# A change to a kernel

A Trainium2 kernel in raw Bass. Each change is traced through the code before it is run; then its result is given, and at the end why.

## The inputs

From the reference program:

~~~python
D_MODEL = 2048
BATCH = 1
SEQ = 256
DEPTH = 2
D_CONV = 512
D_HGRN = 768
D_RET = 768
D_MIX = D_CONV + D_HGRN + D_RET
CONV_WIDTH = 31
HGRN_HEAD_DIM = 128
HGRN_HEADS = D_HGRN // HGRN_HEAD_DIM
RET_HEAD_DIM = 128
RET_HEADS = D_RET // RET_HEAD_DIM
CHUNK = 64
D_FF = 4 * D_MODEL
ROPE_BASE = 10000.0
LN_EPS = 1e-5
DEEPNORM_ALPHA = (2.0 * DEPTH) ** 0.25
DEEPNORM_BETA = (8.0 * DEPTH) ** -0.25
SPLITS = (D_CONV, D_CONV,
          D_HGRN, D_HGRN, D_HGRN, D_HGRN,
          D_RET, D_RET, D_RET, D_RET)
D_IN = sum(SPLITS)
HEAD_DIM = 128
GRID_W = 64
NA_HEADS = 6
NA_WIN_H = 8
NA_WIN_W = 16
DN_HEADS = 6
DN_CONV = 5
DN_CHUNK = 64
MEM_HEADS = 4
MEM_LEN = 256
DIFF_HEADS = 6
DIFF_VDIM = 2 * HEAD_DIM
Q_BLOCK = 128
ROPE_THETA = 10000.0
EPS = 1e-6
N_EVEN = (DEPTH + 1) // 2
N_ODD = DEPTH // 2
NA_W = NA_HEADS * HEAD_DIM
DN_W = DN_HEADS * HEAD_DIM
MEM_W = MEM_HEADS * HEAD_DIM
DIFF_W = DIFF_HEADS * DIFF_VDIM
MIX_W = NA_W + DN_W + MEM_W
def setup_inputs(seed=0):
    out = dict(first_inputs(seed))
    for name, value in second_inputs(seed + 1).items():
        if name != "x":
            out[name + "_2"] = value
    return out
def setup_inputs(seed=0):
    import zlib
    import numpy as np
    out = dict(_drawn_inputs(seed))
    spreads = {}
    factors = {'b_dw': 5.812,
     'conv_ln_g': 8.0,
     'conv_ln_b': 8.0,
     'hgrn_lb': 8.0,
     'hgrn_norm_g': 8.0,
     'ret_gn_g': 8.0,
     'ret_gn_b': 8.0,
     'mem_norm_g_2': 8.0,
     'na_q_norm_2': 8.0,
     'na_k_norm_2': 8.0,
     'na_rpb_2': 8.0,
     'dn_dt_bias_2': 8.0,
     'dn_out_norm_2': 3.271,
     'e_mem_q_norm_2': 8.0,
     'e_mem_k_norm_2': 8.0,
     'df_q_norm_2': 7.211,
     'df_k_norm_2': 8.0,
     'df_subln_2': 12.714,
     'o_mem_q_norm_2': 8.0,
     'o_mem_k_norm_2': 8.0}
    for name, (base, spread) in spreads.items():
        noise = np.random.default_rng([zlib.crc32(name.encode()), seed]).standard_normal(out[name].shape)
        drawn = base * np.exp(spread * noise) if base else spread * noise
        out[name] = __import__('jax').numpy.asarray(drawn.astype(out[name].dtype))
    for name, factor in factors.items():
        out[name] = (out[name] * factor).astype(out[name].dtype)
    return out
~~~

## The kernel

This version passes the check below. Parts that the changes do not touch are left out, as marked.

~~~python
import math
import numpy as np
import concourse.bass as bass
from concourse import mybir
F32 = mybir.dt.float32
F32R = mybir.dt.float32r
I32 = mybir.dt.int32
ACT = mybir.ActivationFunctionType
ALU = mybir.AluOpType
AX_X = mybir.AxisListType.X
P = 128
SEQ = 256
TT = SEQ // P
D = 2048
KT = D // P
NC = 512
# ... lines 17 to 19 left out
HD = 128
HALF = HD // 2
HW = HEADS * HD
CONV_C = 512
CONV_W = 31
D_IN = 2 * CONV_C + 8 * HW
# ... lines 26 to 28 left out
BLOCKS = 8
KB = KT // BLOCKS
AHEAD = 6
class Count:
    def __init__(self, sem, made=0):
        self.sem = sem
        self.made = self.first = made
        self.seen = {}
    def up(self, n=1):
        self.made += n
        return self.sem, n
    def now(self):
        return self.sem, self.made
    def next(self, who, n=1):
        self.seen[who] = self.seen.get(who, self.first) + n
        return self.sem, self.seen[who]
# ... lines 45 to 77 left out
        "c_pairs": np.ascontiguousarray((lev + lev.transpose(2, 1, 0)).reshape(P, 7 * P)),
    }
def set_up(nc, dram, out):
    k = Core()
    k.nc, k.dram, k.out = nc, dram, out
    k.at = {}
    def sb(name, address, shape, dtype=F32):
        size = 4 * int(np.prod(shape[1:]))
        return nc.alloc_sbuf_tensor_at("sb_" + name, shape, dtype, offset=base + address)
    def small(name, shape, dtype=F32):
        at = k.small
        k.small += (4 * int(np.prod(shape[1:])) + 31) // 32 * 32
        assert k.small <= k.small_end, name
        return sb(name, at, shape, dtype)
    k.sb, k.sb_small = sb, small
    K = 1024
    base = k.base = 33 * 512
    k.raw = sb("raw", 0, [P, BLOCKS, KB, NC])
    k.w_lo = sb("w_lo", 0, [P, BLOCKS, KB, NC], F32R)
    k.w_hi = sb("w_hi", 32 * K, [P, BLOCKS, KB, NC], F32R)
    k.x = sb("x", 64 * K, [P, TT, D])
    k.a_hi = sb("a_hi", 80 * K, [P, KT, SEQ], F32R)
    k.a_lo = sb("a_lo", 96 * K, [P, KT, SEQ], F32R)
    k.scratch = 80 * K
    k.p0 = 112 * K
    k.proj = sb("proj", k.p0, [P, TT, D_IN])
    k.f_hi = sb("f_hi", k.p0, [P, KT, SEQ], F32R)
    k.f_lo = sb("f_lo", k.p0 + 16 * K, [P, KT, SEQ], F32R)
    k.relu = sb("relu", k.p0 + 32 * K, [P, 2, TT, NC])
    k.relu2 = sb("relu2", k.p0 + 40 * K, [P, 2, TT, NC])
    t0 = 168 * K
    k.square = sb("square", t0, [P, 4, P])
    k.ident, k.tri, k.tri_t, k.ones = (k.square[:, n, :] for n in range(4))
    k.small, k.small_end = t0 + 2 * K, t0 + 4 * K
    k.stats = small("stats", [P, TT, D // NC, 6])
    k.mv = small("mv", [P, TT, 2])
    k.rstd = small("rstd", [P, TT])
    k.eps = small("eps", [P, 2])
    k.warm = small("warm", [P, 1])
    k.mixer_small = k.small
    k.cos = sb("cos", t0 + 4 * K, [P, TT, HALF])
    k.sin = sb("sin", t0 + 4 * K + 512, [P, TT, HALF])
    k.inv_freq = sb("inv_freq", t0 + 33 * K, [P, HALF])
    k.turns = sb("turns", t0 + 33 * K + 256, [P, TT, HALF])
    k.pos_i = sb("pos_i", t0 + 33 * K + 768, [P, TT], I32)
    k.pos_f = sb("pos_f", t0 + 33 * K + 800, [P, TT])
    k.gain = sb("gain", t0 + 5 * K, [P, D])
    k.shift = sb("shift", t0 + 13 * K, [P, D])
    k.t1 = t0 + 5 * K
    k.t2 = t0 + 21 * K
    k.ps_unit = nc.alloc_psum_tensor("ps_unit", [P, 2, TT, NC], F32)
    k.ps = nc.alloc_psum_tensor("ps_mix", [P, 4, NC], F32)
    def count(*names):
        return (Count(nc.alloc_semaphore(name)) for name in names)
    def later(made, *earlier):
        for old in earlier:
            k.taken_over.append((old, made))
        return (Count(old.sem, made) for old in earlier)
    k.count, k.later, k.taken_over = count, later, []
    k.raw_ready = [nc.alloc_semaphore(f"raw_ready{j}") for j in range(BLOCKS)]
    k.hi_ready = nc.alloc_semaphore("hi_ready")
    k.lo_ready = nc.alloc_semaphore("lo_ready")
    k.block_done = nc.alloc_semaphore("block_done")
    k.evacuated = nc.alloc_semaphore("evacuated")
    k.block0 = dict.fromkeys(("sp", "act", "dve", "pe", "pool"), 0)
    k.relu2_ready = nc.alloc_semaphore("relu2_ready")
    k.f_turned = nc.alloc_semaphore("f_turned")
    k.f_lo_ready = nc.alloc_semaphore("f_lo_ready")
    k.f_hi_ready = nc.alloc_semaphore("f_hi_ready")
    k.stats_ready = nc.alloc_semaphore("stats_ready")
    k.stats_units = 0
    k.consts_in, k.x_in, k.row_in, k.eps_set, k.turn_source = count("consts_in", "x_in", "row_in", "eps_set", "turn_source")
    k.turned, k.turn_hi, k.turn_lo, k.pos_in, k.angles = count("turned", "turn_hi", "turn_lo", "pos_in", "angles")
    k.rotary, k.aggregated, k.root, k.normed, k.dve_step = count("rotary", "aggregated", "root", "normed", "dve_step")
    k.act_step, k.pool_step, k.stored = count("act_step", "pool_step", "stored")
    return k
def sp_units(sp, k, weights, units, column=0):
    first = k.block0["sp"]
    k.block0["sp"] += units * BLOCKS
# ... lines 157 to 162 stand in the diff
        sp.wait_ge(k.block_done, b0 + (s * BLOCKS + j + 1))
        sp.dma_start(k.raw[:, j], w[:, KB * j:KB * (j + 1), bass.ds(column, NC)]).then_inc(k.raw_ready[j], 16)
def act_split(act, k, b0, c):
    j = c % BLOCKS
    act.wait_ge(k.raw_ready[j], b0 * 2 + 16 * (c // BLOCKS + 1))
    k.nc.scalar.activation(k.w_hi[:, j], k.raw[:, j], ACT.Copy).then_inc(k.hi_ready, 1)
def dve_split(dve, k, b0, c):
    j = c % BLOCKS
    dve.wait_ge(k.hi_ready, b0 + (c + 1))
    k.nc.vector.tensor_tensor(k.w_lo[:, j], k.raw[:, j], k.w_hi[:, j].bitcast(F32), ALU.subtract).then_inc(k.lo_ready, 1)
def pe_block(pe, k, b0, c, hi, lo):
    s, j = c // BLOCKS % 2, c % BLOCKS
    if j == 0:
        pe.wait_ge(k.evacuated, b0 + (c + BLOCKS))
    pe.wait_ge(k.lo_ready, b0 + (c + 1))
    for n in range(KB):
        kt = KB * j + n
        for t in range(TT):
            tokens = slice(t * P, (t + 1) * P)
            acc = k.ps_unit[:, s, t, :]
            w_hi, w_lo = k.w_hi[:, j, n, :], k.w_lo[:, j, n, :]
            k.nc.tensor.matmul(acc, hi[:, kt, tokens], w_hi, start=kt == 0, stop=False)
            k.nc.tensor.matmul(acc, hi[:, kt, tokens], w_lo, start=False, stop=False)
            last = k.nc.tensor.matmul(acc, lo[:, kt, tokens], w_hi, start=False, stop=kt == KT - 1)
    last.then_inc(k.block_done, 1)
def pe_units(pe, k, units, tile=None):
    first = k.block0["pe"]
    k.block0["pe"] += units * BLOCKS
    pairs = units // 2
    if tile:
        pe_turn_start(pe, k, tile)
        for c in range(2 * BLOCKS):
            if c < BLOCKS:
                pe_turn_step(pe, k, tile, c)
            pe_block(pe, k, first, c, k.a_hi, k.a_lo)
        first += 2 * BLOCKS
        pairs -= 1
    if pairs:
        with pe.Fori(0, pairs) as i:
            for c in range(2 * BLOCKS):
                pe_block(pe, k, i * (2 * BLOCKS) + first, c, k.a_hi, k.a_lo)
def split_units(eng, k, who, split, units, take=None, last=False):
    first = k.block0[who]
    k.block0[who] += units * BLOCKS
    pairs = units // 2
    def pair(b0, i, ending):
        for s in range(2):
            for c in range(AHEAD, AHEAD + BLOCKS):
                if take and c == AHEAD + BLOCKS - 1:
                    take(b0, s, i)
                if not (ending and s == 1 and c >= BLOCKS):
                    split(eng, k, b0, s * BLOCKS + c)
    loops = pairs - 1 if last else pairs
    if loops:
        with eng.Fori(0, loops) as i:
            pair(i * (2 * BLOCKS) + first, i, False)
    if last:
        pair(first + loops * 2 * BLOCKS, loops, True)
def no_blocks(n):
    pass
class Meanwhile:
    def __init__(self, eng, k, who, block, units, take=None):
        self.eng, self.k, self.block, self.take = eng, k, block, take
        self.ahead = 0 if who == "pe" else AHEAD
        self.first = k.block0[who]
        k.block0[who] += units * BLOCKS
        self.done, self.blocks = 0, units * BLOCKS
# ... lines 230 to 245 left out
def wait_unit(eng, k, b0, s):
    eng.wait_ge(k.block_done, b0 + (s + 2) * BLOCKS)
def act_take_proj(act, k, column=0):
    def take(b0, s, i):
        wait_unit(act, k, b0, s)
        k.nc.scalar.activation(k.proj[:, :, bass.ds(i * (2 * NC) + (column + s * NC), NC)], k.ps_unit[:, s],
# ... lines 252 to 257 left out
def residual(dve, k, b0, u, chunk):
    wait_unit(dve, k, b0, u)
    cols = bass.ds(chunk * NC, NC)
    k.nc.vector.tensor_tensor(k.x[:, :, cols], k.x[:, :, cols], k.ps_unit[:, u % 2],
                              ALU.add).then_inc(k.evacuated, BLOCKS)
    dve.wait_ge(k.evacuated, b0 + (u + 3) * BLOCKS)
    for t in range(TT):
        last = k.nc.vector.bn_stats(k.stats[:, t, bass.ds(chunk, 1), :].rearrange("p c s -> p (c s)"), k.x[:, t, cols])
    last.then_inc(k.stats_ready, 1)
def pe_turn_bank(pe, k, tile, g):
    pe.wait_ge(*k.turn_source.next("pe"))
    if g >= 4:
        pe.wait_ge(*k.turn_lo.next("pe bank"))
    bank = k.ps[:, g % 4, :].rearrange("p (a s) -> p a s", a=KB)
    for n in range(KB):
        for t in range(TT):
            last = k.nc.tensor.transpose(bank[:, n, t * P:(t + 1) * P], tile(KB * g + n, t), k.ident)
# ... lines 275 to 287 left out
def act_turn_bank(act, k, g):
    act.wait_ge(*k.turned.next("act"))
    k.nc.scalar.activation(k.a_hi[:, KB * g:KB * (g + 1), :],
                           k.ps[:, g % 4, :].rearrange("p (a s) -> p a s", a=KB), ACT.Copy).then_inc(*k.turn_hi.up())
def act_turn(act, k):
    for g in range(BLOCKS):
        act_turn_bank(act, k, g)
def dve_turn_bank(dve, k, g):
    dve.wait_ge(*k.turn_hi.next("dve"))
    part = slice(KB * g, KB * (g + 1))
    k.nc.vector.tensor_tensor(k.a_lo[:, part, :], k.ps[:, g % 4, :].rearrange("p (a s) -> p a s", a=KB),
                              k.a_hi[:, part, :].bitcast(F32), ALU.subtract).then_inc(*k.turn_lo.up())
def dve_turn_behind(dve, k):
    def after(chunk):
        banks = range(2 * chunk - 2, 2 * chunk) if chunk else ()
        for g in (*banks, *((6, 7) if chunk == D // NC - 1 else ())):
            dve_turn_bank(dve, k, g)
    return after
def dve_turn(dve, k):
    for g in range(BLOCKS):
        dve_turn_bank(dve, k, g)
def pool_rows(pool, k, *rows):
    for row, to in zip(rows, (k.gain, k.shift)):
        pool.dma_start(to[:], row.partition_broadcast(P)).then_inc(*k.row_in.up(16))
def no_step(chunk):
    pass
def dve_layer_norm(dve, k, units, done, run=no_blocks, after=no_step):
# ... lines 315 to 322 left out
    v.reciprocal(k.rstd[:], k.rstd[:]).then_inc(*k.dve_step.up())
    dve.wait_ge(*k.row_in.next("dve", 32))
    dve.wait_ge(*k.dve_step.now())
    for c in range(D // NC):
        cols = slice(c * NC, (c + 1) * NC)
        for t in range(TT):
            last = v.scalar_tensor_tensor(k.x[:, t, cols], k.x[:, t, cols], k.mv[:, t, 0:1], k.gain[:, cols],
# ... lines 330 to 333 left out
        for t in range(TT):
            last = v.scalar_tensor_tensor(k.x[:, t, cols], k.x[:, t, cols], k.rstd[:, t:t + 1], k.shift[:, cols],
# ... lines 336 to 341 left out
def act_layer_norm(act, k):
    act_sqrt_table(k)
    act.wait_ge(*k.aggregated.next("act"))
    k.nc.scalar.activation(k.rstd[:], k.mv[:, :, 1], ACT.Sqrt, bias=k.eps[:, 0:1]).then_inc(*k.root.up())
# ... lines 346 to 349 left out
FF_GROUPS = D_FF // D
FF_UNITS = 2 * (D // NC)
def sp_feed_forward(sp, k, w1, w2):
    first = k.block0["sp"]
    k.block0["sp"] += FF_GROUPS * FF_UNITS * BLOCKS
    w2_groups = w2.rearrange("(q kt p) n -> p q kt n", kt=KT, p=P)
    w1_rows = w1.rearrange("(kt p) n -> p kt n", p=P)
    with sp.Fori(0, FF_GROUPS) as q:
        b0 = q * (FF_UNITS * BLOCKS) + first
        for u in range(FF_UNITS):
            for j in range(BLOCKS):
                rows = slice(KB * j, KB * (j + 1))
                if u < 4:
                    src = w1_rows[:, rows, bass.ds(q * D + u * NC, NC)]
                else:
                    src = w2_groups[:, bass.ds(q, 1), rows, (u - 4) * NC:(u - 3) * NC].rearrange("p q kt n -> p (q kt) n")
                sp.wait_ge(k.block_done, b0 + (u * BLOCKS + j + 1))
                sp.dma_start(k.raw[:, j], src).then_inc(k.raw_ready[j], 16)
def pe_feed_forward(pe, k, layer, tile, between=None):
    first = k.block0["pe"]
    k.block0["pe"] += FF_GROUPS * FF_UNITS * BLOCKS
    done = layer * FF_GROUPS * 4
    def turn(n, u):
        pe.wait_ge(k.relu2_ready, n + (u + 3))
        pe.wait_ge(k.f_lo_ready, n + (u + 1))
        for kt in range(4):
            bank = k.ps[:, 2 * (u % 2) + kt // 2, :].rearrange("p (a s) -> p a s", a=2)
            for t in range(TT):
                last = k.nc.tensor.transpose(bank[:, kt % 2, t * P:(t + 1) * P],
                                             k.relu2[:, u % 2, t, kt * P:(kt + 1) * P], k.ident)
# ... lines 380 to 406 left out
def act_feed_forward(act, k, layer, between=None):
    first = k.block0["act"]
    k.block0["act"] += FF_GROUPS * FF_UNITS * BLOCKS
    done = layer * FF_GROUPS * 4
    def group(q, between=None):
        b0 = q * (FF_UNITS * BLOCKS) + first
        n = q * 4 + done
        for u in range(FF_UNITS):
            for j in range(AHEAD, AHEAD + 4):
                act_split(act, k, b0, u * BLOCKS + j)
                if between:
                    between(u, j - AHEAD)
# ... lines 419 to 422 left out
            for j in range(AHEAD + 4, AHEAD + 8):
                act_split(act, k, b0, u * BLOCKS + j)
                if between:
                    between(u, j - AHEAD)
# ... lines 427 to 434 left out
def pool_feed_forward(pool, k, layer):
    first = k.block0["pool"]
    k.block0["pool"] += FF_GROUPS * FF_UNITS * BLOCKS
# ... lines 438 to 446 left out
def dve_feed_forward(dve, k, layer, between=None):
    first = k.block0["dve"]
    k.block0["dve"] += FF_GROUPS * FF_UNITS * BLOCKS
    done = layer * FF_GROUPS * 4
    def group(q, between=None):
        b0 = q * (FF_UNITS * BLOCKS) + first
        n = q * 4 + done
        for u in range(FF_UNITS):
            for j in range(AHEAD, AHEAD + 4):
                dve_split(dve, k, b0, u * BLOCKS + j)
                if between:
                    between(u, j - AHEAD)
            if 1 <= u <= 4:
                dve.wait_ge(k.f_hi_ready, n + u)
                part = slice(4 * (u - 1), 4 * u)
                k.nc.vector.tensor_tensor(k.f_lo[:, part, :], turned_unit(k, u - 1), k.f_hi[:, part, :].bitcast(F32),
                                          ALU.subtract).then_inc(k.f_lo_ready, 1)
            for j in range(AHEAD + 4, AHEAD + 8):
                if u >= 4 and j == AHEAD + 7:
                    residual(dve, k, b0, u, u - 4)
                dve_split(dve, k, b0, u * BLOCKS + j)
                if between:
                    between(u, j - AHEAD)
# ... lines 470 to 482 left out
def first_mix_tile(k):
    def tile(kt, t):
        at = P * kt if kt < 4 else HQ + P * (kt - 4) if kt < 10 else RQ + P * (kt - 10)
        return k.proj[:, t, at:at + P]
    return tile
def first_buffers(k):
# ... lines 489 to 511 left out
    k.mem = k.sb("mem", t2, [P, TT, D])
    k.mem_gain = k.sb("mem_gain", k.p0 + 48 * K, [P, D])
    k.mem_stats = k.sb_small("mem_stats", [P, TT, D // NC, 6])
# ... lines 515 to 524 left out
    count = k.count
    k.conv_pad, k.conv_gate, k.h_gate, k.h_qsilu, k.r_gate = count("conv_pad", "conv_gate", "h_gate", "h_qsilu", "r_gate")
    k.conv_weights, k.conv_gated, k.conv_turned, k.conv_back, k.conv_var = \
        count("conv_weights", "conv_gated", "conv_turned", "conv_back", "conv_var")
    k.conv_root, k.conv_linear, k.conv_done, k.h_fT, k.h_f_read = \
        count("conv_root", "conv_linear", "conv_done", "h_fT", "h_f_read")
    k.h_kx, k.h_key, k.h_qT, k.h_query, k.h_cumulated = count("h_kx", "h_key", "h_qT", "h_query", "h_cumulated")
    k.h_o, k.h_square, k.h_msq, k.h_root, k.h_gated = count("h_o", "h_square", "h_msq", "h_root", "h_gated")
    k.r_roped, k.r_rope_free, k.r_qT, k.r_q, k.r_kT = count("r_roped", "r_rope_free", "r_qT", "r_q", "r_kT")
    k.r_k, k.r_o, k.r_var, k.r_root, k.r_key_roped = count("r_k", "r_o", "r_var", "r_root", "r_key_roped")
    k.conv_tap, k.h_rel, k.h_decay, k.h_factors, k.h_scores = count("conv_tap", "h_rel", "h_decay", "h_factors", "h_scores")
    k.h_score_kept, k.r_scores, k.r_kept, k.conv_rows_in, k.conv_norm_in = \
        count("h_score_kept", "r_scores", "r_kept", "conv_rows_in", "conv_norm_in")
    k.h_gain_in, k.h_mask_in, k.r_rows_in, k.h_lb_in, k.h_softplus = \
        count("h_gain_in", "h_mask_in", "r_rows_in", "h_lb_in", "h_softplus")
    k.h_softplus2, k.h_delta, k.h_lb_log, k.h_lbT = count("h_softplus2", "h_delta", "h_lb_log", "h_lbT")
# ... lines 541 to 593 left out
        to = k.proj[:, t, CG:CG + (end - first) * P].rearrange("p (n i) -> p n i", n=end - first)
# ... lines 595 to 693 left out
def pe_hgrn(pe, k, l, run):
# ... lines 695 to 718 left out
    for t in range(TT):
        for h in range(HEADS):
            o = scores[:, t * HEADS + h, :]
            v = slice(HI + h * HD, HI + (h + 1) * HD)
# ... lines 723 to 923 left out
def pool_retention(pool, k, l):
# ... lines 925 to 927 left out
    pool.wait_ge(k.evacuated, 2 * BLOCKS + k.block0["pool"] + RV // NC * BLOCKS)
    pool_rotate(pool, k, RQ)
    pool.sem_inc(*k.r_roped.up())
    pool_rotate(pool, k, RK)
    pool.sem_inc(*k.r_key_roped.up())
# ... lines 933 to 936 left out
def pe_retention(pe, k, l, run):
# ... lines 938 to 966 left out
    pe.wait_ge(*run.evacuated((RG - HQ + NC - 1) // NC))
    o = k.ps[:, 0:3, :].rearrange("p b (a e) -> p (b a) e", a=4)
    for t in range(TT):
        for h in range(HEADS):
            v = slice(RV + h * HD, RV + (h + 1) * HD)
# ... lines 972 to 997 left out
def dve_retention(dve, k, l, run):
# ... lines 999 to 1031 left out
    dve.sem_inc(*k.turn_source.up(BLOCKS - HEADS // 2))
# ... lines 1033 to 1038 left out
    for p in range(HEADS // 2):
        y, gate = pairs_at(k.proj, RQ)(p), pairs_at(k.proj, RG)(p)
        v.tensor_tensor(y, y, gate, ALU.mult).then_inc(*k.turn_source.up())
# ... lines 1042 to 1046 left out
MW = MEM_HEADS * HD
# ... lines 1048 to 1060 left out
OQ, OK, OV, OG = (n * DIFF_W for n in range(4))
def second_buffers(k):
# ... lines 1063 to 1067 left out
    k.normed_x = k.sb("normed_x", k.p0, [P, TT, D])
# ... lines 1069 to 1137 left out
    count, later = k.count, k.later
    k.mem_in, k.gw_in, k.even_rows_in, k.dn_pairs_in = \
        count("mem_in", "gw_in", "even_rows_in", "dn_pairs_in")
    k.o_rows_in, k.dn_tv, k.dn_vs_kept, k.dn_s_done, k.dn_s_kept = \
        count("o_rows_in", "dn_tv", "dn_vs_kept", "dn_s_done", "dn_s_kept")
    k.dn_ks, k.dn_ks_kept, k.dn_qs_done, k.dn_qs_kept, k.dn_tv2 = \
        count("dn_ks", "dn_ks_kept", "dn_qs_done", "dn_qs_kept", "dn_tv2")
    k.dn_v2_kept, k.dn_o, k.dn_o_kept, k.dn_osq, k.dn_oms = count("dn_v2_kept", "dn_o", "dn_o_kept", "dn_osq", "dn_oms")
    k.dn_oroot, = count("dn_oroot")
# ... lines 1147 to 1150 left out
    k.na_bias_in, = count("na_bias_in")
# ... lines 1152 to 1160 left out
    k.dn_beta_done, k.dn_g_done, k.dn_cums, k.dn_cum_kept, k.dn_tri_g = \
        count("dn_beta_done", "dn_g_done", "dn_cums", "dn_cum_kept", "dn_tri_g")
    k.dn_row, k.dn_rel, k.dn_decay, k.dn_gate_gained, k.dn_kk = \
        count("dn_row", "dn_rel", "dn_decay", "dn_gate_gained", "dn_kk")
    k.dn_qk_kept, k.dn_off_ready, k.dn_m_done, k.dn_m_kept, k.dn_up_done = \
        count("dn_qk_kept", "dn_off_ready", "dn_m_done", "dn_m_kept", "dn_up_done")
    k.dn_up_kept, k.dn_rows_kept, k.dn_pad, k.dn_it_done, k.dn_it_kept = \
        count("dn_up_kept", "dn_rows_kept", "dn_pad", "dn_it_done", "dn_it_kept")
    k.dn_e, = count("dn_e")
# ... lines 1170 to 1176 left out
    k.d_o, k.d_sq, k.d_y, k.o_root = count("d_o", "d_sq", "d_y", "o_root")
    k.o_scaled, k.heads_rooted = count("o_scaled", "heads_rooted")
    return free
def act_rms(act, k, src, junk):
# ... lines 1181 to 1184 left out
    k.nc.scalar.activation(k.ss[:, :, 1], k.ss[:, :, 0], ACT.Sqrt, scale=1.0 / D, bias=k.eps[:, 1:2])\
# ... lines 1186 to 1201 left out
def dve_rms(dve, k, src, dst, gain, run=no_blocks, after=no_step):
# ... lines 1203 to 1206 left out
    for c in range(D // NC):
        cols = slice(c * NC, (c + 1) * NC)
        for t in range(TT):
            last = v.scalar_tensor_tensor(dst[:, t, cols], src[:, t, cols], k.ss[:, t, 1:2], gain[:, cols],
                                          ALU.mult, ALU.mult)
        last.then_inc(*k.turn_source.up(2))
        run(1)
        after(c)
def dve_memory(dve, k):
# ... lines 1216 to 1219 left out
    def between(u, j):
        c, t = divmod(j, TT)
        cols = slice(c * NC, (c + 1) * NC)
        if u == 1:
            if j == 0:
                dve.wait_ge(*k.mem_in.next("dve", 32))
            ins = v.bn_stats(k.mem_stats[:, t, c, :], k.mem[:, t, cols])
# ... lines 1227 to 1237 left out
        elif u == 4:
            ins = v.scalar_tensor_tensor(k.mem[:, t, cols], k.mem[:, t, cols], k.mem_root[:, t:t + 1], k.mem_gain[:, cols],
                                         ALU.mult, ALU.mult)
            if t == TT - 1:
                ins.then_inc(*k.turn_source.up(2))
        elif u == 5:
            dve_turn_bank(dve, k, j)
    return between
def act_memory(act, k):
    def between(u, j):
# ... lines 1248 to 1250 left out
        elif u == 5:
            act_turn_bank(act, k, j)
    return between
def pe_memory(pe, k):
    def tile(kt, t):
        return k.mem[:, t, kt * P:(kt + 1) * P]
# ... lines 1257 to 1260 left out
def pe_gate_columns(pe, k):
    pe.wait_ge(*k.gw_lo_ready.next("pe"))
    for t in range(TT):
        tokens = slice(t * P, (t + 1) * P)
        out = k.ps[:, t, 0:DN_GATES]
        for kt in range(KT):
            k.nc.tensor.matmul(out, k.a_hi[:, kt, tokens], k.gw_hi[:, kt, :], start=kt == 0, stop=False)
            k.nc.tensor.matmul(out, k.a_hi[:, kt, tokens], k.gw_lo[:, kt, :], start=False, stop=False)
            last = k.nc.tensor.matmul(out, k.a_lo[:, kt, tokens], k.gw_hi[:, kt, :], start=False, stop=kt == KT - 1)
# ... lines 1270 to 1280 left out
def act_take_columns(act, k, columns):
    def take(b0, s, i):
        wait_unit(act, k, b0, s)
        at = columns[2 * i + s]
        k.nc.scalar.activation(k.proj[:, :, at:at + NC], k.ps_unit[:, s], ACT.Copy).then_inc(k.evacuated, BLOCKS)
    return take
def act_take_memory(act, k):
    def take(b0, s, i):
        wait_unit(act, k, b0, s)
        k.nc.scalar.activation(k.kv[:, :, bass.ds(i * (2 * NC) + s * NC, NC)], k.ps_unit[:, s],
                               ACT.Copy).then_inc(k.evacuated, BLOCKS)
    return take
def pe_attention(pe, k, maps, arrays, run=no_blocks, apart=0):
    tensor = k.nc.tensor
    _, att_e, att_t = arrays
    def turn(n):
# ... lines 1297 to 1299 left out
        for t in range(TT):
            for kt in range(TT):
                last = tensor.transpose(k.ps[:, 2, kt * SEQ + t * P:kt * SEQ + (t + 1) * P],
                                        att_e[:, n % 2, t, kt * P:(kt + 1) * P], k.ident)
        last.then_inc(*k.at_t.up())
    def weigh(n):
# ... lines 1306 to 1309 left out
        for t in range(TT):
            for kt in range(TT):
                last = tensor.matmul(k.ps[:, 3, t * HD:(t + 1) * HD], att_t[:, n % 2, kt, t * P:(t + 1) * P], value(kt),
                                     start=kt == 0, stop=kt == TT - 1)
# ... lines 1314 to 1387 left out
def even_maps(k):
    def cols(buffer, at):
        return lambda t: buffer[:, t, at:at + HD]
    maps = [(k.na_t[:, h, :], k.na_t[:, HEADS + h, :], from_last_column(k.na_bias[:, h]),
             cols(k.proj, NV + h * HD), cols(k.proj, NG + h * HD), cols(k.proj, NQ + h * HD)) for h in range(HEADS)]
    m0 = 2 * HEADS
    return maps + [(k.na_t[:, m0 + h, :], k.na_t[:, m0 + MEM_HEADS + h, :], None,
                    cols(k.kv, MW + h * HD), cols(k.proj, MG + h * HD), cols(k.proj, MQ + h * HD))
# ... lines 1396 to 1399 left out
    for to, src in ((k.na_window[:], d["c_window"]), (k.gain_rows[0:1, :], d["na_q_norm_2"]),
                    (k.gain_rows[1:2, :], d["na_k_norm_2"]), (k.gain_rows[2:3, :], d["e_mem_q_norm_2"]),
                    (k.gain_rows[3:4, :], d["e_mem_k_norm_2"]),
                    (k.dn_rate[:], d["dn_a_log_2"].rearrange("a b c -> (a b c)").partition_broadcast(P)),
                    (k.dn_shift[:], d["dn_dt_bias_2"].rearrange("a b c -> (a b c)").partition_broadcast(P)),
                    (k.dn_norm[:], d["dn_out_norm_2"][0].partition_broadcast(P)), (k.dn_rows[:], d["dn_conv_w_2"][0])):
# ... lines 1406 to 1507 left out
def pe_even_inputs(pe, k, run):
# ... lines 1509 to 1528 left out
    for part in range(3):
# ... lines 1530 to 1533 left out
        if part == 0:
# ... lines 1535 to 1537 left out
            for t in range(TT):
                for at, n, square, gates in ((0, HEADS, k.tri, dirs(0)), (HEADS, HEADS, k.tri_t, dirs(1)),
                                             (DIRS, DIRS, k.ones, slice(0, DIRS))):
# ... lines 1541 to 1674 left out
def dirs(d):
    return slice(d * HEADS, (d + 1) * HEADS)
def late(d):
    return slice((1 - d) * P, (2 - d) * P)
# ... lines 1679 to 1702 left out
        to = k.proj[:, t, MG:MG + (end - first) * P].rearrange("p (n i) -> p n i", n=end - first)
# ... lines 1704 to 1760 left out
def pe_delta(pe, k):
# ... lines 1762 to 1771 left out
    for t in range(TT):
# ... lines 1773 to 1780 left out
        tokens = slice(t * P, (t + 1) * P)
        for x, which in ((0, 1), (2, 0)):
            for h in range(HEADS):
                last = tensor.matmul(key_products(k, t)[:, x + h // 4, h % 4 * P:(h % 4 + 1) * P], k.dn_t[:, 1, h, tokens],
                                     k.dn_t[:, which, h, tokens], start=True, stop=True)
# ... lines 1786 to 1790 left out
    def group(count, kept, g, left, right, turn=False):
# ... lines 1792 to 1801 left out
        last.then_inc(*count.up())
# ... lines 1803 to 1853 left out
def dve_delta(dve, k):
# ... lines 1855 to 1863 left out
        at = 2 * g % HEADS
# ... lines 1865 to 1903 left out
    def by_token(to, scale, tile, out=out):
# ... lines 1905 to 1940 left out
    ins.then_inc(*k.turn_source.up(BLOCKS))
def even_mix_tile(k):
    def tile(kt, t):
        at = NQ + P * kt if kt < HEADS else DG + P * (kt - HEADS) if kt < 2 * HEADS else MQ + P * (kt - 2 * HEADS)
# ... lines 1945 to 1948 left out
def odd_mem_maps(k):
    def cols(buffer, at):
        return lambda t: buffer[:, t, at:at + HD]
    return [(turned_head(k.proj, MQ, h), turned_head(k.kv, 2 * MW, h), None, cols(k.kv, 3 * MW + h * HD),
             cols(k.proj, MG + h * HD), cols(k.proj, MG + h * HD)) for h in range(MEM_HEADS)]
# ... lines 1954 to 1957 left out
    for to, src in ((k.o_rope[:], rope), (k.o_lam_rows[:], lam),
                    (k.o_gain[:, 0, :], d["df_q_norm_2"][0].partition_broadcast(P)),
                    (k.o_gain[:, 1, :], d["df_k_norm_2"][0].partition_broadcast(P)),
                    (k.o_gain[:, 2, :], d["o_mem_q_norm_2"][0].partition_broadcast(P)),
                    (k.o_gain[:, 3, :], d["o_mem_k_norm_2"][0].partition_broadcast(P)),
                    (k.o_subln[:], d["df_subln_2"][0].partition_broadcast(P))):
        pool.dma_start(to, src).then_inc(*k.o_rows_in.up(16))
def rotate_in_place(own, k, which, at, step, tiles=range(TT), run=no_blocks):
# ... lines 1966 to 1996 left out
def act_odd_attention(act, k, run):
# ... lines 1998 to 2055 left out
    for h in range(0, HEADS, 2):
        cols = k.proj[:, :, OG + h * 2 * HD:OG + (h + 2) * 2 * HD]
        a.activation(cols, cols, ACT.Silu).then_inc(*k.o_gate_done.up())
# ... lines 2059 to 2069 left out
def pe_odd_attention(pe, k, run):
# ... lines 2071 to 2085 left out
    for n in range(HEADS + 2):
# ... lines 2087 to 2095 left out
        if 1 <= n <= HEADS:
# ... lines 2097 to 2099 left out
            for t in range(TT):
                for kt in range(TT):
                    last = tensor.transpose(k.ps[:, 2, kt * SEQ + t * P:kt * SEQ + (t + 1) * P],
                                            k.att_e[:, (n - 1) % 2, t, kt * P:(kt + 1) * P], k.ident)
            last.then_inc(*k.d_t.up())
        if n >= 2:
# ... lines 2106 to 2111 left out
            for t in range(TT):
                for kt in range(TT):
                    last = tensor.matmul(k.ps[:, 3, t * 2 * HD:(t + 1) * 2 * HD], k.att_t[:, h % 2, kt, t * P:(t + 1) * P],
                                         k.proj[:, kt, OV + h * 2 * HD:OV + (h + 1) * 2 * HD], start=kt == 0, stop=kt == TT - 1)
# ... lines 2116 to 2119 left out
def dve_odd_attention(dve, k, run):
# ... lines 2121 to 2128 left out
    for which in range(2):
# ... lines 2130 to 2160 left out
    dve_divide(dve, k, SS_K, DIFF_MAPS)
    scale_heads(k, k.proj, OK, DIFF_MAPS, SS_K, 1).then_inc(*k.o_scaled.up())
    step(scale_heads(k, k.proj, OK, DIFF_MAPS, SS_K, 0))
    run(2)
    rotate_in_place(v, k, 1, OK, step, tiles=(0,), run=run).then_inc(*k.o_keys.up())
    run(71 - run.done)
    for n in range(HEADS + 2):
        run(2)
        if 1 <= n <= HEADS:
            m = 2 * (n - 1)
            e0, e1 = k.att_e[:, (n - 1) % 2], k.att_s[:, (n - 1) % 2]
            dve.wait_ge(*k.d_e.next("dve"))
            step(v.reciprocal(k.att_sum[:, m:m + 2, :], k.att_sum[:, m:m + 2, :]))
            step(v.tensor_scalar(k.att_sum[:, m + 1, :], k.att_sum[:, m + 1, :], k.lam[:, 2:3], None, ALU.mult))
            for t in range(TT):
                last = v.tensor_scalar(e1[:, t, :], e1[:, t, :], k.att_sum[:, m + 1, t:t + 1], None, ALU.mult)
            step(last)
            for t in range(TT):
                last = v.scalar_tensor_tensor(e0[:, t, :], e0[:, t, :], k.att_sum[:, m, t:t + 1], e1[:, t, :],
                                              ALU.mult, ALU.subtract)
            last.then_inc(*k.d_a.up())
        run(1)
        if n < HEADS:
            dve.wait_ge(*k.d_s.next("dve"))
            v.tensor_reduce(k.att_max[:, 2 * n:2 * n + 2, :], k.ps[:, 0:2, :].rearrange("p m (t s) -> p m t s", t=TT),
                            AX_X, ALU.max, negate=True).then_inc(*k.d_max.up())
        if n >= 2:
            h = n - 2
            dve.wait_ge(*k.d_sq.next("dve"))
            v.tensor_tensor(k.proj[:, :, OV + h * 2 * HD:OV + (h + 1) * 2 * HD], k.ps[:, 3, :].rearrange("p (t e) -> p t e", t=TT),
                            k.o_subln[:].unsqueeze(1).to_broadcast([P, TT, 2 * HD]), ALU.mult).then_inc(*k.d_y.up())
    dve.wait_ge(*k.o_root.next("dve"))
    step(v.reciprocal(k.o_ss[:], k.o_ss[:]))
    step(v.tensor_scalar(k.o_ss[:], k.o_ss[:], 1.0 - LAM_INIT, None, ALU.mult))
    run.rest()
    dve.wait_ge(*k.d_y.now())
    for h in range(HEADS):
        if h % 2 == 0:
            dve.wait_ge(*k.o_gate_done.next("dve"))
        cols = slice(h * 2 * HD, (h + 1) * 2 * HD)
        for t in range(TT):
            y, gate = k.proj[:, t, OV:OV + DIFF_W][:, cols], k.proj[:, t, OG:OG + DIFF_W][:, cols]
            last = v.scalar_tensor_tensor(y, y, k.o_ss[:, t, h:h + 1], gate, ALU.mult, ALU.mult)
        last.then_inc(*k.turn_source.up(1 + (BLOCKS - HEADS) * (h == HEADS - 1)))
def odd_mix_tile(k):
    def tile(kt, t):
        at = OV + P * kt if kt < DIFF_MAPS else MG + P * (kt - DIFF_MAPS)
        return k.proj[:, t, at:at + P]
    return tile
CONV_UNITS = 2 * CONV_C // NC
IN_UNITS, OUT_UNITS, MEM_UNITS = D_IN // NC, D // NC, 4 * MW // NC
ODD_UNITS = 4 * DIFF_W // NC
DELTA_UNITS = 4 * HW // NC
FIRST_SUMS = DEPTH * (OUT_UNITS + FF_GROUPS * OUT_UNITS)
EVEN_COLUMNS = [MQ, MG, 0, NC, 2 * NC, 5 * NC, 4 * NC, 3 * NC]
def x_tile(k):
    return lambda kt, t: k.x[:, t, kt * P:(kt + 1) * P]
def rows_tile(buffer):
    return lambda kt, t: buffer[:, t, kt * P:(kt + 1) * P]
def tokens(ap):
    return ap.rearrange("(t p) d -> p t d", p=P)
def two_blocks_kernel(nc, dram, out):
    k = set_up(nc, dram, out)
    first_buffers(k)
    second_buffers(k)
    d = dram
    with nc.Block() as block:
# ... lines 2228 to 2236 stand in the diff
            sp_units(sp, k, d["o_w_mem_kv_2"][0], MEM_UNITS // 2)
            sp_units(sp, k, d["e_w_in_2"][0], DELTA_UNITS, DQ)
            for at in EVEN_COLUMNS:
                sp_unit(sp, k, d["e_w_in_2"][0], 0, k.block0["sp"], 0, at if at < MQ else at + W_MEM - MQ)
                k.block0["sp"] += BLOCKS
            sp_units(sp, k, d["e_w_out_2"][0], OUT_UNITS)
            sp_units(sp, k, d["o_w_in_2"][0], IN_UNITS - ODD_UNITS, MQ)
            sp_units(sp, k, d["o_w_in_2"][0], ODD_UNITS)
            sp_units(sp, k, d["o_w_out_2"][0], OUT_UNITS)
            for c in range(OUT_UNITS):
                sp.wait_ge(k.stats_ready, FIRST_SUMS + OUT_UNITS + c + 1)
                cols = slice(c * NC, (c + 1) * NC)
                sp.dma_start(tokens(k.out[0])[:, :, cols], k.x[:, :, cols]).then_inc(*k.stored.up(16))
            sp.wait_ge(*k.stored.now())
        @block.gpsimd
        def _(pool):
            pool.sem_inc(k.relu2_ready, 2)
            nc.gpsimd.memset(k.eps[:, 0:1], LN_EPS)
            nc.gpsimd.memset(k.eps[:, 1:2], EPS).then_inc(*k.eps_set.up())
            with nc.allow_non_contiguous_dma(reason="positions"):
                pool.dma_start(k.pos_i[:], d["positions"].rearrange("a (t p) -> p (a t)", p=P)).then_inc(*k.pos_in.up(16))
            pool.dma_start(k.inv_freq[:], d["c_inv_freq"][0].partition_broadcast(P)).then_inc(*k.pos_in.up(16))
            for l in range(DEPTH):
                if l:
                    pool.wait_ge(*k.turned.next("pool", BLOCKS))
                pool_first_rows(pool, k, l)
                pool_hgrn(pool, k)
                pool_retention(pool, k, l)
                pool.wait_ge(*k.turned.next("pool", BLOCKS if l else 2 * BLOCKS))
                pool_rows(pool, k, d["ln1_g"][l], d["ln1_b"][l])
                pool.wait_ge(*k.turned.next("pool", BLOCKS))
                pool_rows(pool, k, d["ln2_g"][l], d["ln2_b"][l])
                if l == DEPTH - 1:
                    pool.dma_start(k.mem[:], tokens(d["mem_2"][0])).then_inc(*k.mem_in.up(16))
                    pool.dma_start(k.mem_gain[:], d["mem_norm_g_2"].partition_broadcast(P)).then_inc(*k.mem_in.up(16))
                k.block0["pool"] += (IN_UNITS + OUT_UNITS) * BLOCKS
                pool_feed_forward(pool, k, l)
            pool.wait_ge(*k.normed.next("pool", BLOCKS))
            pool_rows(pool, k, d["e_ln_g_2"][0])
            with nc.allow_non_contiguous_dma(reason="24 columns"):
                gates = d["e_w_in_2"][0].rearrange("(kt p) n -> p kt n", p=P)[:, :, W_GATES:W_GATES + DN_GATES]
                pool.dma_start(k.gw_raw[:], gates).then_inc(*k.gw_in.up(16))
            pool.wait_ge(*k.turned.next("pool", 2 * BLOCKS))
            pool_even_rows(pool, k)
            pool_delta(pool, k)
            pool.wait_ge(*k.turned.next("pool", BLOCKS))
            pool_rows(pool, k, d["o_ln_g_2"][0])
            pool.wait_ge(*k.turned.next("pool", BLOCKS))
            pool_odd_rows(pool, k)
            pool_odd_attention(pool, k)
        @block.scalar
# ... lines 2288 to 2296 stand in the diff
                if l == 0:
                    act_positions(act, k)
                act_hgrn(act, k, l, run)
                act_retention(act, k, l, run)
                act_turn(act, k)
                split_units(act, k, "act", act_split, OUT_UNITS)
                act_layer_norm(act, k)
                act_turn(act, k)
                act_feed_forward(act, k, l, act_memory(act, k) if l == DEPTH - 1 else None)
                if l < DEPTH - 1:
                    act_layer_norm(act, k)
            run = Meanwhile(act, k, "act", act_split, MEM_UNITS, act_take_memory(act, k))
            run(1)
            act_layer_norm(act, k)
            run(10)
            act.wait_ge(*k.normed.next("act", BLOCKS))
            act_rms(act, k, k.x, k.normed_x)
            run(6)
            act_gate_split(act, k)
            run.rest()
            act_turn(act, k)
            split_units(act, k, "act", act_split, DELTA_UNITS, act_take_proj(act, k, DQ))
            run = Meanwhile(act, k, "act", act_split, IN_UNITS - DELTA_UNITS, act_take_columns(act, k, EVEN_COLUMNS))
            act_even_inputs(act, k, run)
            act_even_attention(act, k)
            act_delta(act, k)
            act_turn(act, k)
            split_units(act, k, "act", act_split, OUT_UNITS)
            act_root_mean_square(act, k)
            act_turn(act, k)
            split_units(act, k, "act", act_split, IN_UNITS - ODD_UNITS, act_take_proj(act, k, MQ))
            act_odd_attention(act, k, Meanwhile(act, k, "act", act_split, ODD_UNITS, act_take_proj(act, k)))
            act_turn(act, k)
            split_units(act, k, "act", act_split, OUT_UNITS, last=True)
        @block.vector
        def _(dve):
# ... lines 2333 to 2345 stand in the diff
                if l == 0:
                    dve_positions(dve, k)
                dve_conv(dve, k, l, run)
                dve_hgrn(dve, k, l, run)
                dve_retention(dve, k, l, run)
                dve_turn(dve, k)
                split_units(dve, k, "dve", dve_split, OUT_UNITS, dve_take_residual(dve, k))
                dve_layer_norm(dve, k, OUT_UNITS, k.turn_source, after=dve_turn_behind(dve, k))
                dve_scale_residual(dve, k)
                dve_feed_forward(dve, k, l, dve_memory(dve, k) if l == DEPTH - 1 else None)
                if l < DEPTH - 1:
                    dve_layer_norm(dve, k, FF_GROUPS * OUT_UNITS, k.turn_source, after=dve_turn_behind(dve, k))
            run = Meanwhile(dve, k, "dve", dve_split, MEM_UNITS)
            dve_layer_norm(dve, k, FF_GROUPS * OUT_UNITS, k.normed, run)
            run(14 - run.done)
            dve.wait_ge(*k.row_in.next("dve", 16))
            dve_rms(dve, k, k.x, k.normed_x, k.gain, run)
            run(20 - run.done)
            dve_gate_split(dve, k)
            run.rest()
            dve_turn(dve, k)
            split_units(dve, k, "dve", dve_split, DELTA_UNITS)
            dve_gate_columns(dve, k)
            dve_even_inputs(dve, k, Meanwhile(dve, k, "dve", dve_split, IN_UNITS - DELTA_UNITS))
            dve_even_attention(dve, k)
            dve_delta(dve, k)
            dve_turn(dve, k)
            split_units(dve, k, "dve", dve_split, OUT_UNITS, dve_take_residual(dve, k))
            dve.wait_ge(*k.row_in.next("dve", 16))
            dve_mean_square(dve, k, OUT_UNITS)
            dve_rms(dve, k, k.x, k.normed_x, k.gain, after=dve_turn_behind(dve, k))
            split_units(dve, k, "dve", dve_split, IN_UNITS - ODD_UNITS)
            dve_odd_attention(dve, k, Meanwhile(dve, k, "dve", dve_split, ODD_UNITS))
            dve_turn(dve, k)
            split_units(dve, k, "dve", dve_split, OUT_UNITS, dve_take_residual(dve, k), last=True)
        @block.tensor
        def _(pe):
            pe.sem_inc(k.block_done, BLOCKS)
            pe.sem_inc(k.f_turned, 2)
            pe.wait_ge(*k.consts_in.next("pe", 16))
            for l in range(DEPTH):
                pe_units(pe, k, CONV_UNITS, x_tile(k))
                run = Meanwhile(pe, k, "pe", pe_block, IN_UNITS - CONV_UNITS)
                pe_conv(pe, k, l, run)
                pe_hgrn(pe, k, l, run)
                pe_retention(pe, k, l, run)
                pe_units(pe, k, OUT_UNITS, first_mix_tile(k))
                pe_feed_forward(pe, k, l, x_tile(k), pe_memory(pe, k) if l == DEPTH - 1 else None)
            pe_turn_end(pe, k)
            pe_units(pe, k, MEM_UNITS)
            pe_units(pe, k, DELTA_UNITS, rows_tile(k.normed_x))
            pe_gate_columns(pe, k)
            pe_even_inputs(pe, k, Meanwhile(pe, k, "pe", pe_block, IN_UNITS - DELTA_UNITS))
            pe_even_attention(pe, k)
            pe_delta(pe, k)
            pe_units(pe, k, OUT_UNITS, even_mix_tile(k))
            pe_units(pe, k, IN_UNITS - ODD_UNITS, rows_tile(k.normed_x))
            pe_odd_attention(pe, k, Meanwhile(pe, k, "pe", pe_block, ODD_UNITS))
            pe_units(pe, k, OUT_UNITS, odd_mix_tile(k))
    for old, made in k.taken_over:
        assert old.made == made, old.sem
INPUTS = ("x", "positions", "w_in", "w_dw", "b_dw", "conv_ln_g", "conv_ln_b", "hgrn_lb", "hgrn_norm_g", "ret_gn_g", "ret_gn_b",
          "w_out", "ln1_g", "ln1_b", "w_ff1", "w_ff2", "ln2_g", "ln2_b", "mem_2", "mem_norm_g_2", "e_ln_g_2", "e_w_in_2",
          "e_w_mem_kv_2", "e_w_out_2", "na_q_norm_2", "na_k_norm_2", "na_rpb_2", "dn_conv_w_2", "dn_a_log_2", "dn_dt_bias_2",
          "dn_out_norm_2", "e_mem_q_norm_2", "e_mem_k_norm_2", "o_ln_g_2", "o_w_in_2", "o_w_mem_kv_2", "o_w_out_2",
          "df_q_norm_2", "df_k_norm_2", "df_lambda_2", "df_subln_2", "o_mem_q_norm_2", "o_mem_k_norm_2")
def kernel(**inputs):
# ... lines 2413 to 2420 left out
    out = nc.dram_tensor("out_0_dram", (1, SEQ, D), F32, kind="ExternalOutput").ap()
# ... lines 2422 to 2424 left out
~~~

## The check

Each version is built for the chip and then run in the instruction-level simulator with its race detector on. The run must end, and the outputs must be finite and agree with the reference within bounds. A version can fail by a data race, a semaphore race, a deadlock, NaN or inf, wrong values, a read of memory that it has not written, or a refusal by the build. The simulator fills memory that was never written with NaN and refuses most reads of bytes that still belong to an earlier tile. The race detector takes semaphore waits and drains, with what follows from them, as order. Queue order serves between TensorE's matmuls and transposes, except in the row-tile case below; on another engine it does not order a compute instruction's write after an earlier compute instruction's read, whatever the distance. It also counts as data races, when nothing orders them, two engines on one PSUM bank and 32-partition quadrant, reads included; two matmuls from different row tiles of one tiling mode into one bank and quadrant; and two Pool instructions in which different Q7 cores both read or both write the same 16 partitions, the cores being counted from each operand's start partition. A wait on an engine's compute instruction covers its earlier compute instructions. Most reads of SBUF or PSUM bytes last written under another tensor's name are refused, padding included.

## Change 1, to the kernel above

~~~diff
--- before.py
+++ after.py
@@ -157,6 +157,16 @@
     with sp.Fori(0, units // 2) as i:
         for s in range(2):
             sp_unit(sp, k, weights, 0, i * (2 * BLOCKS) + first, s, i * (2 * NC) + (column + s * NC))
+def sp_first_units(sp, k, x, weights):
+    w = weights.rearrange("(kt p) n -> p kt n", p=P)
+    for c in range(CONV_UNITS // 2 * BLOCKS):
+        j, at = c % BLOCKS, c // BLOCKS * NC
+        if c % 2 == 0 and c // 2 < D // NC:
+            cols = slice(c // 2 * NC, (c // 2 + 1) * NC)
+            sp.dma_start(k.x[:, :, cols], tokens(x)[:, :, cols]).then_inc(*k.x_in.up(16))
+        sp.wait_ge(k.block_done, c + 1)
+        sp.dma_start(k.raw[:, j], w[:, KB * j:KB * (j + 1), at:at + NC]).then_inc(k.raw_ready[j], 16)
+    k.block0["sp"] += CONV_UNITS // 2 * BLOCKS
 def sp_unit(sp, k, weights, row, b0, s, column):
     w = weights[row:row + D, :].rearrange("(kt p) n -> p kt n", p=P)
     for j in range(BLOCKS):
@@ -2228,9 +2238,12 @@
         @block.sync
         def _(sp):
             sp.dma_start(k.square[:], d["c_square"].rearrange("p (a b) -> p a b", a=4)).then_inc(*k.consts_in.up(16))
-            sp.dma_start(k.x[:], tokens(d["x"][0])).then_inc(*k.x_in.up(16))
+            sp_first_units(sp, k, d["x"][0], d["w_in"][0])
             for l in range(DEPTH):
-                sp_units(sp, k, d["w_in"][l], IN_UNITS)
+                if l == 0:
+                    sp_units(sp, k, d["w_in"][l], IN_UNITS - CONV_UNITS // 2, CONV_UNITS // 2 * NC)
+                else:
+                    sp_units(sp, k, d["w_in"][l], IN_UNITS)
                 sp_units(sp, k, d["w_out"][l], OUT_UNITS)
                 sp_feed_forward(sp, k, d["w_ff1"][l], d["w_ff2"][l])
             sp_units(sp, k, d["e_w_mem_kv_2"][0], MEM_UNITS // 2)
@@ -2288,9 +2301,13 @@
         def _(act):
             for c in range(AHEAD):
                 act_split(act, k, 0, c)
+                act_turn_bank(act, k, c)
+            for g in range(AHEAD, BLOCKS):
+                act_turn_bank(act, k, g)
             act.wait_ge(*k.eps_set.next("act"))
             for l in range(DEPTH):
-                act_turn(act, k)
+                if l:
+                    act_turn(act, k)
                 split_units(act, k, "act", act_split, CONV_UNITS, act_take_proj(act, k))
                 run = Meanwhile(act, k, "act", act_split, IN_UNITS - CONV_UNITS, act_take_proj(act, k, HQ))
                 act_conv(act, k, l, run)
@@ -2333,13 +2350,14 @@
             dve.sem_inc(k.evacuated, 2 * BLOCKS)
             dve.sem_inc(k.f_lo_ready, 2)
             dve.wait_ge(*k.consts_in.next("dve", 16))
-            dve.wait_ge(*k.x_in.next("dve", 16))
-            nc.vector.memset(k.rstd[:], 0.0).then_inc(*k.turn_source.up(BLOCKS))
-            for c in range(AHEAD):
-                dve_split(dve, k, 0, c)
+            for g in range(BLOCKS):
+                if g % 2 == 0:
+                    dve.wait_ge(*k.x_in.next("dve", 16))
+                    dve.sem_inc(*k.turn_source.up(2))
+                if g < AHEAD:
+                    dve_split(dve, k, 0, g)
+                dve_turn_bank(dve, k, g)
             for l in range(DEPTH):
-                if l == 0:
-                    dve_turn(dve, k)
                 dve_scale_residual(dve, k)
                 split_units(dve, k, "dve", dve_split, CONV_UNITS)
                 run = Meanwhile(dve, k, "dve", dve_split, IN_UNITS - CONV_UNITS)
~~~

### Trace

1. Hunks in diff order.
 - H1 adds `sp_first_units`. It issues DMAs into `k.x` by column chunk (`x_in`) and into `k.raw[:, j]` (`raw_ready[j]`), waits on `block_done`, and advances `block0["sp"]` by `CONV_UNITS // 2 * BLOCKS`.
 - H2 replaces the single `k.x` DMA with that call. For layer 0 it gives `sp_units` a count of `IN_UNITS - CONV_UNITS // 2` and a start column of `CONV_UNITS // 2 * NC`.
 - H3 has ACT interleave `act_split` with `act_turn_bank`, and skips `act_turn` for l = 0.
 - H4 has DVE wait on `x_in` four times, raise `turn_source` by 2 each time, and interleave `dve_split` with `dve_turn_bank`. The memset of `k.rstd` and the layer 0 `dve_turn` are gone.

2. Constants. `HW = HEADS * HD` is 768, since the reference has D_RET = 768 with heads of 128. D_IN = 1024 + 8·768 = 7168. IN_UNITS = 7168/512 = 14, CONV_UNITS = 1024/512 = 2, `CONV_UNITS // 2` = 1, OUT_UNITS = 4, BLOCKS = 8.

3. H1 by hand. The loop runs c = 0..7, so j = c and at = 0. The x chunk DMAs are issued at c = 0, 2, 4, 6, columns 0:512, 512:1024, 1024:1536 and 1536:2048, so all 2048 columns are covered. The wait `block_done >= c + 1` goes up to 8, and PE starts with `pe.sem_inc(k.block_done, BLOCKS)`, so every wait is met without any block being consumed. Unit 0 (8 blocks, columns 0:512) is loaded and `block0["sp"]` becomes 8. Shapes: `k.raw[:, j]` is [P, 2, 512] and the source is `[P, KB, NC]`; they match.

4. H2, layer 0: `sp_units(sp, k, w, 13, 512)`. Does the function handle an odd count? The diff context prints the whole loop: `with sp.Fori(0, units // 2) as i:`, then `for s in range(2):`, then one `sp_unit`, directly followed by the next definition. 13 // 2 = 6 trips of two units is 12 units. Meanwhile `k.block0["sp"] += units * BLOCKS` adds 104.
 - First trip: first = 8, so b0 = 8. Unit s = 0 waits 9..16 and takes columns 512:1024. Unit s = 1 waits 17..24 and takes columns 1024:1536.
 - Middle trip i = 3: b0 = 56, columns 512 + 3072 = 3584 onward, which is unit 7 as expected.
 - Last trip i = 5: b0 = 88, columns 5632:6144 (unit 11) and 6144:6656 (unit 12).
 Columns 6656:7168, unit 13, are loaded by nothing. `block0["sp"]` is nevertheless 8 + 104 = 112.

5. What does SP do next? `sp_units(sp, k, d["w_out"][0], OUT_UNITS)` has first = 112. Its first wait is `block_done >= 113`. With 8 preset, that needs 105 blocks consumed by PE: all 104 of units 0 to 12, plus block 104, the first block of unit 13.

6. Can block 104 be consumed? `pe_block` waits `lo_ready >= 105`. DVE's split of block 104 waits `hi_ready >= 105`. ACT's split of block 104 waits `raw_ready[0] >= 16 * (104 // 8 + 1)` = 224. SP has issued one DMA into block 0 for unit 0 and 12 for units 1 to 12: 13 × 16 = 208. The next DMA that raises `raw_ready[0]` is behind the wait for 113. No other printed line increments `raw_ready`.
 The cycle is SP → block_done 113 → PE block 104 → lo_ready → hi_ready → raw_ready[0] 224 → SP. It does not depend on timing.

7. Do the consumers really ask for unit 13? ACT and DVE cover `split_units(CONV_UNITS)` plus `Meanwhile(IN_UNITS - CONV_UNITS)`: 2 + 12 = 14 units, with AHEAD = 6 blocks running early. PE runs `pe_units(CONV_UNITS)` plus 12 units, also 14. So 112 blocks are expected and 104 are supplied. The omitted part of `Meanwhile` can only alter when block 104 is asked for: SP needs block 104 consumed before it issues anything more.

8. H3 and H4 start-up: can an earlier stall occur? DVE at g = 0 waits x_in 16, raises `turn_source` by 2, then waits `hi_ready >= 1`. ACT supplies that from `raw_ready[0] = 16`. DVE then waits `turn_hi` 1. ACT waits `turned`, which PE raises after `turn_source` 1. PE's bank 4 waits for `turn_lo` 1, made by DVE at g = 0. For g = 6, 7 there are no splits, and ACT turns those banks in its second loop. `turn_source` totals 4 × 2 = 8 = BLOCKS, as the memset gave. The order matches on both engines and nothing stalls here.
 PE's interleaved blocks: block 0 needs `lo_ready` 1 and `evacuated` 8, preset to 16. Blocks 6 and later come from `split_units`, reached after all turns. The turn step's body is left out, so how many banks lead a block is not visible.

9. The `rstd` memset removed: who reads `rstd` first? The printed reader in `act_layer_norm` is a write by Sqrt from `k.mv`, then the DVE reciprocal. The body of `act_sqrt_table` is left out; a `warm` buffer exists, and nothing printed makes it read `rstd`. Not decided by the printed lines.

10. `x_in` is shared by four DMAs. SP's waits are all pre-satisfied, so the four chunks are in flight together while DVE waits for 16, then 32, 48 and 64. The Trainium skill's page on DMA bandwidth and descriptors says the count of two in-flight DMAs on one semaphore can reach the threshold before the first has fully landed, since engines finish independently. So on the chip chunk 1's partial increments can help meet 16 and a transpose could read stale `k.x`. Whether the check's detector counts DMAs issued in order on one queue as mixing is not stated. This is a real rival finding, as a semaphore race or a data race on `k.x`.

11. Weighing. The missing unit 13 stops every schedule in layer 0's mixer: SP stands at 113, ACT at 224 on `raw_ready[0]`. The shared `x_in` comes earlier in time but depends on how completions are modelled; the hang is certain. The forecast is a deadlock, with the semaphore race second.

Verdict before the run: it deadlocks (chance of passing: 2 in 100).

### Result

The version failed with a semaphore race.

~~~text
SemaphoreRace: DVE (I-5689) waits for semaphore $118 x_in >= 16, which can be met by SP (I-175) (incremented it to 16) and also by SP (I-190) (incremented it to 64): on hardware the wait may pass after either.
~~~

## Trying a fix

Step 10 found it: I-175 takes `x_in` to 16 and I-190 to 64 with no order between them. SP waiting for each chunk before issuing the next supplies that order without another semaphore. Steps 4 to 6 hold too: the odd count of 13 is mended by loading both convolution units first.

~~~diff
--- before.py
+++ after.py
@@ -160,12 +160,14 @@
 def sp_first_units(sp, k, x, weights):
     w = weights.rearrange("(kt p) n -> p kt n", p=P)
-    for c in range(CONV_UNITS // 2 * BLOCKS):
+    for c in range(CONV_UNITS * BLOCKS):
         j, at = c % BLOCKS, c // BLOCKS * NC
         if c % 2 == 0 and c // 2 < D // NC:
             cols = slice(c // 2 * NC, (c // 2 + 1) * NC)
+            if c:
+                sp.wait_ge(*k.x_in.now())
             sp.dma_start(k.x[:, :, cols], tokens(x)[:, :, cols]).then_inc(*k.x_in.up(16))
         sp.wait_ge(k.block_done, c + 1)
         sp.dma_start(k.raw[:, j], w[:, KB * j:KB * (j + 1), at:at + NC]).then_inc(k.raw_ready[j], 16)
-    k.block0["sp"] += CONV_UNITS // 2 * BLOCKS
+    k.block0["sp"] += CONV_UNITS * BLOCKS
 def sp_unit(sp, k, weights, row, b0, s, column):
     w = weights[row:row + D, :].rearrange("(kt p) n -> p kt n", p=P)
@@ -2242,5 +2244,5 @@
             for l in range(DEPTH):
                 if l == 0:
-                    sp_units(sp, k, d["w_in"][l], IN_UNITS - CONV_UNITS // 2, CONV_UNITS // 2 * NC)
+                    sp_units(sp, k, d["w_in"][l], IN_UNITS - CONV_UNITS, CONV_UNITS * NC)
                 else:
                     sp_units(sp, k, d["w_in"][l], IN_UNITS)
~~~

SP now waits for 16, 32 and 48 before chunks 1, 2 and 3, so every increment beyond a DVE wait follows those it counted. These waits depend only on earlier DMAs. The first helper loads 16 blocks and `sp_units` 12 more units, giving 112 blocks from column 1024 on. The remaining risk is the removed `rstd` memset, if a left-out line reads that buffer first, or the left-out turn steps. Chance of passing: 84 in 100.

The patched version passed the check.

One number above needs care: 112 blocks is the total, of which the helper loads 16 and `sp_units` loads the 96 from column 1024 on. The pass confirms that the ordered chunks and the even split work together; no run tested either edit alone, and the patched version was not run on a chip. The race is cured with more order than needed: the chunk DMAs no longer overlap one another, and SP's later weight DMAs queue behind each wait. The early unit loads stay. `sp_units` still drops a unit for an odd count.

## Why change 1 failed

A wait for at least a count of DMA increments is safe only if every increment it did not count is ordered after the wait or after the increments it counted. The message shows the breach: the wait for 16 can be met by I-175 or by I-190, and nothing orders the later increment. The Trainium skill's page on DMA bandwidth and descriptors gives the ground: engines finish independently, so two DMAs in flight on one semaphore can fill each other's count. The single `k.x` DMA protected the original.

A chip could be harmed: that page records stale partitions seen on trn2 from this sharing. Here DVE could raise `turn_source`, and PE could transpose `k.x`, too soon. This kernel on a chip: not run.

The trace in hindsight. Step 10 had the real cause but left it open because the detector's treatment of one queue "is not stated". The check lists a semaphore race among its failures, though it does not define one, and step 10 had itself said that the engines finish independently; together they pointed strongly to it.

Step 11 then ranked the hang first as certain. It set the race aside as dependent on completion modelling, although DVE's first `x_in` wait stands before its first split, long before block 104. A wait that several unordered increments can meet is a fault whichever of them lands first.

The second fault, of steps 4 to 6, follows from the printed code. One sentence of step 6 is too wide: `sp_feed_forward` is a printed function that also increments `raw_ready`. Its DMAs are issued by SP too, after the wait for 113, so the cycle stands. That hang never showed in a run, since the race stopped the version first and the patched version mended both together: it preloads 2 units and passes `IN_UNITS - CONV_UNITS`, which is 12.

To carry over. When one load is split into several DMAs that keep one semaphore and the consumer waits for partial counts, check whether something orders each later DMA after the earlier wait or after the increments which that wait counted. If nothing does, the race ranks ahead of a hang that comes later in the program.
